# A change to a kernel

A Trainium2 kernel in raw Bass. Each change is traced through the code before it is run; then its result is given, and at the end why.

## The inputs

From the reference program:

~~~python
D_MODEL = 2048
BATCH = 1
SEQ = 256
DEPTH = 1
N_ATTN_HEADS = 8
ATTN_HEAD_DIM = 128
ATTN_WIDTH = N_ATTN_HEADS * ATTN_HEAD_DIM
Q_BLOCK = 128
LRU_WIDTH = D_MODEL // 2
LRU_BLOCKS = 8
LRU_BLOCK = LRU_WIDTH // LRU_BLOCKS
CONV_WIDTH = 4
LRU_C = 8.0
D_FF = ((8 * D_MODEL // 3 + 255) // 256) * 256
N_MOD = 9
EPS = 1e-6
IN_WIDTHS = (ATTN_WIDTH, ATTN_WIDTH, ATTN_WIDTH, LRU_WIDTH, LRU_WIDTH, D_MODEL, D_MODEL)
IN_TOTAL = sum(IN_WIDTHS)
IN_SPLITS = tuple(int(s) for s in np.cumsum(IN_WIDTHS)[:-1])
kernel_name = "hybrid_stickbreak_rglru_macaron_adaln"
_drawn_inputs = setup_inputs
def setup_inputs(seed: int = 0) -> dict:
    key = jax.random.key(seed)
    ks = jax.random.split(key, 24)
    f32 = jnp.float32
    def nrm(k, shape, std):
        return jax.random.normal(k, shape, f32) * std
    u = jax.random.uniform(ks[13], (DEPTH, LRU_WIDTH), f32, 0.9, 0.999)
    a0 = u ** (1.0 / LRU_C)
    lam = jnp.log(a0) - jnp.log1p(-a0)
    return {
        "x": nrm(ks[0], (BATCH, SEQ, D_MODEL), 1.0),
        "c": nrm(ks[1], (BATCH, D_MODEL), 1.0),
        "w_ada": nrm(ks[2], (DEPTH, D_MODEL, N_MOD * D_MODEL), 0.5 * D_MODEL ** -0.5),
        "b_ada": nrm(ks[3], (DEPTH, N_MOD * D_MODEL), 0.01),
        "norm_ffn1": 1.0 + nrm(ks[4], (DEPTH, D_MODEL), 0.01),
        "w_ffn1_in": nrm(ks[5], (DEPTH, D_MODEL, 2 * D_FF), D_MODEL ** -0.5),
        "w_ffn1_out": nrm(ks[6], (DEPTH, D_FF, D_MODEL), D_FF ** -0.5),
        "norm_mix": 1.0 + nrm(ks[7], (DEPTH, D_MODEL), 0.01),
        "w_in": nrm(ks[8], (DEPTH, D_MODEL, IN_TOTAL), D_MODEL ** -0.5),
        "conv_w": nrm(ks[9], (DEPTH, CONV_WIDTH, LRU_WIDTH), CONV_WIDTH ** -0.5),
        "conv_b": nrm(ks[10], (DEPTH, LRU_WIDTH), 0.01),
        "w_rg_gate": nrm(ks[11], (DEPTH, LRU_BLOCKS, LRU_BLOCK, LRU_BLOCK), LRU_BLOCK ** -0.5),
        "b_rg_gate": nrm(ks[12], (DEPTH, LRU_WIDTH), 0.01),
        "w_in_gate": nrm(ks[14], (DEPTH, LRU_BLOCKS, LRU_BLOCK, LRU_BLOCK), LRU_BLOCK ** -0.5),
        "b_in_gate": nrm(ks[15], (DEPTH, LRU_WIDTH), 0.01),
        "lru_lambda": lam,
        "w_branch_attn": nrm(ks[16], (DEPTH, ATTN_WIDTH, D_MODEL), ATTN_WIDTH ** -0.5),
        "w_branch_lru": nrm(ks[17], (DEPTH, LRU_WIDTH, D_MODEL), LRU_WIDTH ** -0.5),
        "w_out": nrm(ks[18], (DEPTH, D_MODEL, D_MODEL), D_MODEL ** -0.5),
        "norm_ffn2": 1.0 + nrm(ks[19], (DEPTH, D_MODEL), 0.01),
        "w_ffn2_in": nrm(ks[20], (DEPTH, D_MODEL, 2 * D_FF), D_MODEL ** -0.5),
        "w_ffn2_out": nrm(ks[21], (DEPTH, D_FF, D_MODEL), D_FF ** -0.5),
        "norm_final": 1.0 + nrm(ks[22], (D_MODEL,), 0.01),
    }
def setup_inputs(seed=0):
    import zlib
    import numpy as np
    out = dict(_drawn_inputs(seed))
    spreads = {}
    factors = {'b_ada': 5.525,
     'norm_ffn1': 8.0,
     'norm_mix': 8.0,
     'conv_b': 8.0,
     'w_rg_gate': 2.8,
     'b_rg_gate': 64.0,
     'b_in_gate': 59.212,
     'norm_ffn2': 56.606,
     'norm_final': 31.828}
    for name, (base, spread) in spreads.items():
        noise = np.random.default_rng([zlib.crc32(name.encode()), seed]).standard_normal(out[name].shape)
        drawn = base * np.exp(spread * noise) if base else spread * noise
        out[name] = __import__('jax').numpy.asarray(drawn.astype(out[name].dtype))
    for name, factor in factors.items():
        out[name] = (out[name] * factor).astype(out[name].dtype)
    return out
~~~

## The kernel

This version passes the check below. Parts that the changes do not touch are left out, as marked.

~~~python
from contextlib import ExitStack
import concourse.bass as bass
from concourse import mybir
ALU = mybir.AluOpType
ACT = mybir.ActivationFunctionType
AX = mybir.AxisListType
F32 = mybir.dt.float32
F32R = mybir.dt.float32r
BF16 = mybir.dt.bfloat16
P = 128
COLS = 512
RING = 4
JOB = 1024
MASKED = -1e30
def macaron_layer(nc, x, c, w_ada, b_ada, norm_ffn1, w_ffn1_in, w_ffn1_out, norm_mix, w_in,
# ... lines 16 to 18 left out
    D = x.shape[2]
    S = x.shape[1]
    TB = S // P
    KT = D // P
    FF = w_ffn1_out.shape[1]
    W = w_branch_attn.shape[1]
    HEADS = W // P
# ... lines 26 to 29 left out
    IN_SUBS = KT // 2
    PAIRS = FF // COLS
    OUT_SUBS = FF // P // 2
    BR_SUBS = HEADS // 2
    N_OUT = D // COLS
    PROJ = 10
    GATES = 2 * N_OUT
    G_FFN = [0, 0]
    G_MIX = PAIRS * 2 * IN_SUBS + N_OUT * OUT_SUBS
    G_GATES = G_MIX + PROJ * IN_SUBS
    G_BR = G_GATES + GATES * IN_SUBS
    G_OUT = G_BR + N_OUT * 2 * BR_SUBS
# ... lines 42 to 55 stand in the diff
        return mod * D + half * JOB
    def subs(w):
        return w[0].rearrange("(s q p) n -> s p q n", q=2, p=P)
    v_ffn_in = [subs(w_ffn1_in), subs(w_ffn2_in)]
    v_ffn_out = [subs(w_ffn1_out), subs(w_ffn2_out)]
    v_in, v_attn, v_lru, v_out = subs(w_in), subs(w_branch_attn), subs(w_branch_lru), subs(w_out)
    v_ada = w_ada[0].rearrange("(p k) n -> p k n", k=UNITS)
# ... lines 63 to 66 left out
    with ctx:
        def sb(name, shape, dt=F32):
            return ctx.enter_context(nc.sbuf_tensor(name, shape, dt))
        def sem(name):
            return ctx.enter_context(nc.semaphore(name))
        resid = sb("resid", [P, TB, D])
# ... lines 73 to 79 left out
        stage = sb("stage", [P, TB * COLS])
        tm = sb("tm", [P, TB * COLS])
# ... lines 82 to 88 left out
        colA = sb("colA", [P, 112])
        colB = sb("colB", [P, 96])
        mods = sb("mods", [P, 6, KT])
        ssq = sb("ssq", [P, TB, 4])
        stat = sb("stat", [P, 4, TB])
        sp = sb("sp", [P, 8, HEADS])
        rowsA, rowsB = mod_row[0:112, 0:P], mod_row[0:96, P:2 * P]
        GAIN, SHIFT = [0, 2, 4], [1, 3, 5]
        mod_at = {1: 0, 0: 1, 4: 2, 3: 3, 7: 4, 6: 5}
        def region(*tensors):
            with ExitStack() as r:
                return [r.enter_context(nc.sbuf_tensor(n, s, d)) for n, s, d in tensors]
        final_gain, = region(("final_gain", [P, D], F32))
        act_hi = sb("act_hi", [P, KT, S], F32R)
        act_lo = sb("act_lo", [P, KT, S], F32R)
        head_ring, head_acc, x_turned, xn_h = region(
            ("head_ring", [P, HEAD_RING, JOB], F32), ("head_acc", [P, 4, JOB], F32),
            ("x_turned", [P, KT, S], F32), ("xn_h", [P, TB, D], F32))
        xn, = region(("xn", [P, TB, D], F32))
# ... lines 108 to 118 left out
        hid_hi = sb("hid_hi", [P, FF // P, S], F32R)
        hid_lo = sb("hid_lo", [P, FF // P, S], F32R)
        ps = ctx.enter_context(nc.psum_tensor("ps", [P, 8, COLS], F32))
        w_gate_r = gate_row[:, 0:HEADS * P].rearrange("p (n d) -> p n d", n=HEADS)
        w_gate_i = gate_row[:, HEADS * P:].rearrange("p (n d) -> p n d", n=HEADS)
        A_NORM = [0, 16, 32]
        A_BIAS = {1: 48, 0: 64, 4: 80, 3: 96}
        B_TAP, B_CONVB, B_BR, B_BI, B_LAM = 0, 32, 40, 48, 56
        B_BIAS = {7: 64, 6: 80}
        SMALLS = len(A_NORM) + len(A_BIAS) + 5 + len(B_BIAS)
        def bias_cols(mod, half):
            t, at = (colA, A_BIAS[mod]) if mod in A_BIAS else (colB, B_BIAS[mod])
            return t[:, at + 8 * half:at + 8 * half + 8]
        small_landed = sem("small_landed")
        c_landed = sem("c_landed")
        x_landed = [sem(f"x_landed{t}") for t in range(TB)]
        head_landed = [sem(f"head_landed{i}") for i in range(HEAD_RING)]
        w_landed = [sem(f"w_landed{i}") for i in range(RING)]
# ... lines 137 to 143 left out
        sub_multiplied = sem("sub_multiplied")
        unit_added = sem("unit_added")
        acc_free = sem("acc_free")
        mods_made = sem("mods_made")
        pool_step = sem("pool_step")
# ... lines 149 to 154 stand in the diff
        squared = sem("squared")
        ms_ready = sem("ms_ready")
        rstd_ready = sem("rstd_ready")
        xn_ready = sem("xn_ready")
        xn_turned = sem("xn_turned")
        x_kept = sem("x_kept")
        y_ready = sem("y_ready")
        y_hi = sem("y_hi")
        y_lo = sem("y_lo")
        silu_done = sem("silu_done")
        tm_written = sem("tm_written")
        turned = sem("turned")
# ... lines 167 to 180 left out
        lam_abs = sem("lam_abs")
        lam_exp = sem("lam_exp")
# ... lines 183 to 194 left out
        out_ready = sem("out_ready")
        T_FFN = [0, PAIRS + 8 + N_OUT]
        T_MIX = PAIRS
        T_BR = PAIRS + 8
        L_FFN = [0, PAIRS + N_OUT]
# ... lines 200 to 205 stand in the diff
        def sqs(stage_no):
            return 8 * stage_no
        block = ctx.enter_context(nc.Block())
        @block.sync
        def _(sp_):
            def load_w(view, s, col, g, j, first=False):
                if not first:
                    sp_.wait_ge(lo_split, g - RING + 1)
                sp_.dma_start(w_raw[:, j % RING, :].rearrange("p (q n) -> p q n", q=2),
                              view[s, :, :, bass.ds(col, COLS)]).then_inc(w_landed[j % RING], 16)
            def load_unit(col, n, u, at=None):
                sp_.wait_ge(unit_added, n - 1)
                src = v_ada[:, u, bass.ds(col, JOB)] if at is None else \
                    v_ada[:, bass.ds(at, 1), bass.ds(col, JOB)].rearrange("p a n -> p (a n)")
                sp_.dma_start(ada_ring[:, u % 2, :], src).then_inc(ada_landed[u % 2], 16)
            def load_bias(job):
                mod, half = JOBS[job]
                sp_.dma_start(gate_row[0:1, half * JOB:(half + 1) * JOB],
                              v_bada[:, mod, half * JOB:(half + 1) * JOB]).then_inc(bias_landed, 16)
            sp_.dma_start(ccol[:, :], c[0].rearrange("(p k) -> p k", k=UNITS)).then_inc(c_landed, 16)
            x_v = x[0].rearrange("(t p) d -> t p d", p=P)
            for t in range(TB):
                sp_.dma_start(resid[:, t, :], x_v[t]).then_inc(x_landed[t], 16)
            smalls = [(rowsA[at:at + KT, :], src[0].rearrange("(k p) -> k p", p=P))
                      for at, src in zip(A_NORM, (norm_ffn1, norm_mix, norm_ffn2))]
            smalls += [(rowsA[at:at + KT, :], v_bada[0, mod, :].rearrange("(k p) -> k p", p=P))
                       for mod, at in A_BIAS.items()]
            smalls += [(rowsB[B_TAP:B_TAP + HEADS * TAPS, :], conv_w[0].rearrange("j (k p) -> (j k) p", p=P))]
            smalls += [(rowsB[at:at + HEADS, :], src[0].rearrange("(k p) -> k p", p=P))
                       for at, src in ((B_CONVB, conv_b), (B_BR, b_rg_gate), (B_BI, b_in_gate), (B_LAM, lru_lambda))]
# ... lines 236 to 268 stand in the diff
                if f == 0:
# ... lines 270 to 286 stand in the diff
                for j in range(IN_SUBS):
                    i = ch * IN_SUBS + j
                    load_w(v_in, j, proj_col[ch], G_MIX + i, i)
                    if i == 2 * RING:
                        sp_.wait_ge(resid_added, TB * N_OUT)
                        for dst, src in ((w_gate_r, w_rg_gate), (w_gate_i, w_in_gate)):
                            sp_.dma_start(dst, src[0].rearrange("n c d -> c n d")).then_inc(lru_w_landed, 16)
                    for u in units_after((i - IN_SUBS) % 32, 32) if ch in range(1, 9) else ():
                        job = job0_of["proj"] + (i - IN_SUBS) // 32
                        load_unit(job_col(job), UNITS_BEFORE + job * UNITS + u, u)
            sp_.wait_ge(gates_done, HEADS)
# ... lines 298 to 334 left out
            def step(ins):
                n_step[0] += 1
                ins.then_inc(pool_step, 1)
                pool.wait_ge(pool_step, n_step[0])
# ... lines 339 to 397 left out
        def _(act):
            def round_hi(g, j, first=False):
                act.wait_ge(w_landed[j % RING], (g - j) * (16 // RING) + 16 * (j // RING + 1))
                if not first:
                    act.wait_ge(sub_multiplied, g - RING + 1)
                act.copy(w_hi[:, j % RING, :], w_raw[:, j % RING, :]).then_inc(hi_rounded, 1)
# ... lines 404 to 408 left out
            def square_chunk(stage_no, n, r0):
                for t in range(TB):
                    act.wait_ge(resid_added, TB * (r0 + n) + t + 1)
                    square(stage_no, TB * n + t, t, n)
            def rstd(stage_no):
                act.wait_ge(ms_ready, stage_no + 1)
                act.activation(stat[:, 3, :], stat[:, 2, :], ACT.Sqrt).then_inc(rstd_ready, 1)
            def round_y(stage_no, q):
                act.wait_ge(y_ready, PIECES * stage_no + q + 1)
                act.copy(act_hi[:, 2 * q:2 * q + 2, :], y_space(q)).then_inc(y_hi, 1)
            def round_turned(dst, k, count):
                act.wait_ge(turned, count)
                act.copy(dst[:, bass.ds(k, 4), :], ps[:, 4:6, :].rearrange("p b (k s) -> p (b k) s", s=S)).then_inc(turn_hi, 1)
            act.wait_ge(c_landed, 16)
            act.activation(ccol[:, :], ccol[:, :], ACT.Silu).then_inc(c_ready, 1)
            for t in range(TB):
                act.wait_ge(x_landed[t], 16)
# ... lines 426 to 465 stand in the diff
                    round_hi(g + i, i)
                    if i == 4:
                        round_turned(hid_hi, 4 * (PAIRS - 1), t0 + PAIRS)
                    if j == 3 and n:
                        square_chunk(1 if f == 0 else 3, n - 1, R_FFN[f])
# ... lines 471 to 474 left out
            def behind_norm(g, r0, stage_no):
                for j in range(RING - 1):
                    round_hi(g + j, j)
                last_chunk(r0, stage_no)
                for q in range(3):
                    round_y(stage_no, q)
                round_hi(g + RING - 1, RING - 1)
                for q in range(3, PIECES):
                    round_y(stage_no, q)
                for j in range(RING, IN_SUBS):
                    round_hi(g + j, j)
            ffn(0)
            def lru_gate(b):
                act.wait_ge(gates_summed, b + 1)
                bank = ps[:, 6 + b % 2, :]
                act.activation(lru_r[:, b, :], bank[:, 0:S], ACT.Sigmoid, bias=colB[:, B_BR + b:B_BR + b + 1])
                act.activation(lru_i[:, b, :], bank[:, S:2 * S], ACT.Sigmoid,
                               bias=colB[:, B_BI + b:B_BI + b + 1]).then_inc(gates_done, 1)
# ... lines 493 to 576 left out
        def _(dve):
            n_step = [0]
            def step(ins, wait=True):
                n_step[0] += 1
                ins.then_inc(dve_step, 1)
                if wait:
                    dve.wait_ge(dve_step, n_step[0])
            def split_lo(g, j):
                dve.wait_ge(hi_rounded, g + 1)
                dve.tensor_tensor(w_lo[:, j % RING, :], w_raw[:, j % RING, :],
                                  w_hi[:, j % RING, :].bitcast(F32), ALU.subtract).then_inc(lo_split, 1)
            def add_unit(n, u, dst, src, landed, count, jobs_before=None):
                dve.wait_ge(landed, count)
                if u == 0:
                    if jobs_before is not None:
                        dve.wait_ge(acc_free, jobs_before + 1)
                    dve.tensor_scalar(dst, src, ccol[:, 0:1], None, ALU.mult).then_inc(unit_added, 1)
                else:
                    dve.wait_ge(unit_added, n)
                    dve.scalar_tensor_tensor(out=dst, in0=src, scalar=ccol[:, u:u + 1], in1=dst,
                                             op0=ALU.mult, op1=ALU.add).then_inc(unit_added, 1)
            def job_unit(job, u):
                add_unit(job * UNITS + (UNITS_BEFORE + u), u, acc[:, :], ada_ring[:, u % 2, :],
                         ada_landed[u % 2], job * (16 * UNITS // 2) + 16 * (u // 2 + 1), jobs_before=job)
            def job_unit_at(job, b, u):
                dve.wait_ge(ada_landed[u % 2], b * 32 + 16 * (job * UNITS // 2 + u // 2 + 1))
                dve.wait_ge(unit_added, b * 4 + (UNITS_BEFORE + job * UNITS + u))
                dve.scalar_tensor_tensor(out=acc[:, :], in0=ada_ring[:, u % 2, :], scalar=ccol[:, bass.ds(b * 4 + u, 1)],
                                         in1=acc[:, :], op0=ALU.mult, op1=ALU.add).then_inc(unit_added, 1)
            def mean_square(stage_no):
                dve.wait_ge(squared, sqs(stage_no + 1))
                step(dve.tensor_reduce(stat[:, 0, :], ssq[:, :, :], AX.X, ALU.add))
# ... lines 609 to 628 stand in the diff
                                            mods[:, SHIFT[stage_no], 2 * q + k:2 * q + k + 1], ALU.mult, ALU.add)
                ins.then_inc(y_ready, 1)
            def y_low(stage_no, q):
                dve.wait_ge(y_hi, PIECES * stage_no + q + 1)
                dve.tensor_tensor(act_lo[:, 2 * q:2 * q + 2, :], y_space(q),
                                  act_hi[:, 2 * q:2 * q + 2, :].bitcast(F32), ALU.subtract).then_inc(y_lo, 1)
            def split_turned(hi, lo, k, count):
                dve.wait_ge(turn_hi, count)
                dve.tensor_tensor(lo[:, bass.ds(k, 4), :], ps[:, 4:6, :].rearrange("p b (k s) -> p (b k) s", s=S),
                                  hi[:, bass.ds(k, 4), :].bitcast(F32), ALU.subtract).then_inc(turn_lo, 1)
            def add_resid(n, g_end, half):
                dve.wait_ge(sub_multiplied, g_end)
                for t in range(TB):
                    prod = stage[:, t * COLS:(t + 1) * COLS]
                    r = resid[:, t, n * COLS:(n + 1) * COLS]
                    step(dve.scalar_tensor_tensor(out=prod, in0=ps[:, 2 * (n % 2) + t, :], scalar=half,
# ... lines 645 to 651 stand in the diff
                dve.memset(sp[:, 2, :], 0.0).then_inc(cols_ready, 1)
# ... lines 653 to 658 stand in the diff
                step(dve.tensor_scalar(q_, e, 2.0, None, ALU.add))
                step(dve.reciprocal(s2, q_))
                step(dve.tensor_tensor(s1, e, s2, ALU.mult))
                step(dve.tensor_tensor(s2, s1, s1, ALU.mult))
                step(dve.tensor_scalar(pw, s2, 1.0 / 17.0, None, ALU.mult))
                for k in (15, 13, 11, 9, 7, 5, 3):
                    step(dve.scalar_tensor_tensor(out=pw, in0=pw, scalar=1.0 / k, in1=s2, op0=ALU.add, op1=ALU.mult))
                step(dve.scalar_tensor_tensor(out=pw, in0=pw, scalar=1.0, in1=s1, op0=ALU.add, op1=ALU.mult))
                step(dve.tensor_scalar(q_, lam, -1.0, 0.0, ALU.mult, ALU.max))
# ... lines 668 to 732 stand in the diff
                    split_lo(g + i, i)
                    if i == 2:
                        product(g, PAIRS * (f + 1))
                    if i == 4:
                        split_turned(hid_hi, hid_lo, 4 * (PAIRS - 1), l0 + PAIRS)
                    if j == 2 and n:
# ... lines 739 to 747 stand in the diff
                add_resid(N_OUT - 1, g, half)
# ... lines 749 to 760 stand in the diff
                        split_lo(g + RING - 1, RING - 1)
                for j in range(RING, IN_SUBS):
                    split_lo(g + j, j)
            ffn(0)
            def conv(b0):
                dve.wait_ge(turn_kept, 1 + b0 // 4)
                for tap in range(TAPS - 1, -1, -1):
                    back = TAPS - 1 - tap
                    for b in range(b0, b0 + 4):
                        w = colB[:, B_TAP + tap * HEADS + b:B_TAP + tap * HEADS + b + 1]
                        if back == 0:
                            ins = dve.tensor_scalar(xc[:, b, :], xr_t[:, b, :], w, colB[:, B_CONVB + b:B_CONVB + b + 1],
                                                    ALU.mult, ALU.add)
                        else:
                            ins = dve.scalar_tensor_tensor(out=xc[:, b, back:S], in0=xr_t[:, b, 0:S - back], scalar=w,
# ... lines 776 to 886 left out
                    split_turned(act_hi, act_lo, 4 * (N_OUT - 1), L_BR + N_OUT)
                if j == 2 and n:
                    if n == 1:
                        dve.wait_ge(mods_made, 12)
                    add_resid(n - 1, G_OUT + n * IN_SUBS, 1.0)
            ffn(1)
            add_resid(N_OUT - 1, G_FFN[1] + 2 * PAIRS * IN_SUBS + N_OUT * OUT_SUBS, 0.5)
            mean_square(3)
            dve.wait_ge(gain_landed, 16)
            for q in range(N_OUT):
                for t in range(TB):
                    r = resid[:, t, q * COLS:(q + 1) * COLS]
                    dve.scalar_tensor_tensor(out=r, in0=r, scalar=stat[:, 3, t:t + 1],
                                             in1=final_gain[:, q * COLS:(q + 1) * COLS],
                                             op0=ALU.mult, op1=ALU.mult).then_inc(out_ready, 1)
        @block.tensor
        def _(pe):
            def multiply(g, j, s, k, hi, lo, start, stop):
                pe.wait_ge(lo_split, g + 1)
                for q in range(2):
                    w_h = w_hi[:, j % RING, q * COLS:(q + 1) * COLS]
                    w_l = w_lo[:, j % RING, q * COLS:(q + 1) * COLS]
                    for t in range(TB):
                        x_h, x_l = (a[:, k + q, t * P:(t + 1) * P] for a in (hi, lo))
                        o = ps[:, s + t, :]
                        pe.matmul(o, x_h, w_h, start=(start and q == 0), stop=False)
                        pe.matmul(o, x_h, w_l, start=False, stop=False)
                        ins = pe.matmul(o, x_l, w_h, start=False, stop=(stop and q == 1))
                ins.then_inc(sub_multiplied, 1)
            def turn(src, bank, done, count=1):
                for k in range(4):
                    for t in range(TB):
                        at = k * S + t * P
                        ins = pe.transpose(ps[:, bank + at // COLS, at % COLS:at % COLS + P],
                                           src[:, t * COLS + k * P:t * COLS + (k + 1) * P], ident[:, :])
                ins.then_inc(done, count)
            def turn_xn(stage_no, src):
                for q in range(PIECES):
                    pe.wait_ge(xn_ready, PIECES * stage_no + q + 1)
                    for k in range(2):
                        for t in range(TB):
                            ins = pe.transpose(ps[:, q, k * S + t * P:k * S + (t + 1) * P],
                                               src[:, t, (2 * q + k) * P:(2 * q + k + 1) * P], ident[:, :])
                    ins.then_inc(xn_turned, 1)
            def first_chunk(g, stage_no, inner=None):
                for j in range(IN_SUBS):
                    pe.wait_ge(y_lo, PIECES * stage_no + j + 1)
# ... lines 934 to 966 stand in the diff
                g += IN_SUBS
                for i in range(N_OUT * OUT_SUBS):
                    n, j = divmod(i, OUT_SUBS)
                    if i == 0:
                        pe.wait_ge(silu_done, PAIRS * (f + 1))
                        pe.wait_ge(turn_lo, l0 + PAIRS - 1)
                    if j == 0 and n >= 2:
                        pe.wait_ge(resid_added, TB * (R_FFN[f] + n - 1))
                    if i == OUT_SUBS - 2:
                        pe.wait_ge(turn_lo, l0 + PAIRS)
                    multiply(g + i, i, 2 * (n % 2), 2 * j, hid_hi, hid_lo, j == 0, j == OUT_SUBS - 1)
                    if i == 1:
                        pe.wait_ge(tm_written, t0 + PAIRS)
# ... lines 980 to 1079 left out
~~~

## The check

Each version is built for the chip and then run in the instruction-level simulator with its race detector on. The run must end, and the outputs must be finite and agree with the reference within bounds. A version can fail by a data race, a semaphore race, a deadlock, NaN or inf, wrong values, a read of memory that it has not written, or a refusal by the build. The simulator fills memory that was never written with NaN and refuses most reads of bytes that still belong to an earlier tile.

## Change 1, to the kernel above

~~~diff
--- before.py
+++ after.py
@@ -42,14 +42,21 @@
     G_FFN[1] = G_OUT + N_OUT * IN_SUBS
     assert all(g % RING == 0 for g in (G_MIX, G_GATES, G_BR, G_OUT, G_FFN[1]))
     UNITS = KT
-    HEAD_JOBS = [(1, 0), (0, 0), (1, 1), (0, 1)]
     JOBS = [(2, 0), (2, 1), (3, 0), (3, 1), (4, 0), (4, 1), (6, 0), (6, 1), (7, 0), (7, 1),
             (5, 0), (5, 1), (8, 0), (8, 1)]
-    UNITS_BEFORE = len(HEAD_JOBS) * UNITS
+    UNITS_BEFORE = N_OUT * UNITS
     HEAD_RING = 8
-    LOOP_JOBS = 5
+    LOOP_JOBS = (PAIRS - 3) // 2
+    HEAD_CHUNKS = [(0, 6), (FF, 2), (COLS, 0)]
+    HEAD_SUBS = 2 * len(HEAD_CHUNKS)
+    LOAD_BEHIND = [6, 8, 10, 12, 16, 18]
+    SPLIT_BEHIND = [8, 10, 12, 14, 20, 22]
+    assert PAIRS % 2 == 1 and (HEAD_SUBS * N_OUT) % RING == 0
+    def head_subs(behind, q, u):
+        return [HEAD_SUBS * o + i for o in range(q + 1) if o < N_OUT
+                for i, at in enumerate(behind) if at == UNITS * (q - o) + u]
     def units_after(j, window):
-        step = {32: 1.75, 28: 1.5, 24: 1.25}[window]
+        step = {32: 1.75, 24: 1.25}[window]
         return [u for u in range(UNITS) if int(u * step) == j]
     def job_col(job):
         mod, half = JOBS[job]
@@ -149,6 +156,7 @@
         consts_made = sem("consts_made")
         dve_step = sem("dve_step")
         c_ready = sem("c_ready")
+        head_mods = sem("head_mods")
         rows_turned = sem("rows_turned")
         cols_ready = sem("cols_ready")
         job_summed = sem("job_summed")
@@ -200,6 +208,9 @@
         L_BR = PAIRS
         R_FFN, R_OUT = [0, 2 * N_OUT], N_OUT
         job0_of = {"ffn_out": LOOP_JOBS, "proj": 8, "br": 11, "ffn2": 12}
+        OUT_JOBS = 8 - LOOP_JOBS
+        REST = (IN_SUBS + N_OUT * OUT_SUBS) // OUT_JOBS
+        assert REST * OUT_JOBS == IN_SUBS + N_OUT * OUT_SUBS
         PIECES = IN_SUBS
         def y_space(q):
             return (stage, tm)[q // 2 % 2][:, (q % 2) * 2 * S:(q % 2 + 1) * 2 * S].rearrange("p (k s) -> p k s", s=S)
@@ -236,33 +247,45 @@
             smalls += [(rowsB[at:at + KT, :], v_bada[0, mod, :].rearrange("(k p) -> k p", p=P))
                        for mod, at in B_BIAS.items()]
             assert len(smalls) == SMALLS
-            for job, (mod, half) in enumerate(HEAD_JOBS):
+            def head_weights(q, u):
+                for g in head_subs(LOAD_BEHIND, q, u):
+                    o, i = divmod(g, HEAD_SUBS)
+                    load_w(v_ffn_in[0], 2 * o + i % 2, HEAD_CHUNKS[i // 2][0], g, g, first=(g < RING))
+            v_ada1 = w_ada[0].rearrange("(p k) (m d) -> p k m d", k=UNITS, m=9)
+            for q in range(N_OUT):
                 for u in range(UNITS):
-                    n = job * UNITS + u
+                    n = q * UNITS + u
                     if n >= HEAD_RING:
                         sp_.wait_ge(unit_added, n - HEAD_RING + 1)
-                    sp_.dma_start(head_ring[:, n % HEAD_RING, :],
-                                  v_ada[:, u, mod * D + half * JOB:mod * D + (half + 1) * JOB])\
-                       .then_inc(head_landed[n % HEAD_RING], 16)
-                    if n < SMALLS:
-                        sp_.dma_start(*smalls[n]).then_inc(small_landed, 16)
+                    sp_.dma_start(head_ring[:, n % HEAD_RING, :].rearrange("p (m d) -> p m d", m=2),
+                                  v_ada1[:, u, 0:2, q * COLS:(q + 1) * COLS]).then_inc(head_landed[n % HEAD_RING], 16)
+                    for i in range(2 * n, min(2 * n + 2, SMALLS)):
+                        sp_.dma_start(*smalls[i]).then_inc(small_landed, 16)
+                    head_weights(q, u)
+            for u in range(UNITS):
+                head_weights(N_OUT, u)
             def ffn(f):
                 g0 = G_FFN[f]
-                for j in range(IN_SUBS):
-                    load_w(v_ffn_in[f], j, 0, g0 + j, j, first=(g0 + j < RING))
                 if f == 0:
                     load_bias(0)
                     load_bias(1)
                 else:
+                    for j in range(IN_SUBS):
+                        load_w(v_ffn_in[f], j, 0, g0 + j, j)
                     sp_.wait_ge(resid_added, TB * (R_OUT + N_OUT))
                     load_bias(12)
                     load_bias(13)
+                    for j in range(2 * IN_SUBS):
+                        load_w(v_ffn_in[f], j % IN_SUBS, (FF, COLS)[j // IN_SUBS], g0 + IN_SUBS + j, j)
+                for j in range(2 * IN_SUBS):
+                    load_w(v_ffn_in[f], j % IN_SUBS, (FF + COLS, 2 * COLS)[j // IN_SUBS],
+                           g0 + 3 * IN_SUBS + j, j)
                 def pairs(lo, hi, job0):
                     with sp_.Fori(lo, hi) as b:
                         for j in range(4 * IN_SUBS):
                             ch = j // IN_SUBS
-                            col = b * (2 * COLS) + [FF, COLS, FF + COLS, 2 * COLS][ch]
-                            load_w(v_ffn_in[f], j % IN_SUBS, col, g0 + IN_SUBS + b * (4 * IN_SUBS) + j, j)
+                            col = b * (2 * COLS) + [FF + 2 * COLS, 3 * COLS, FF + 3 * COLS, 4 * COLS][ch]
+                            load_w(v_ffn_in[f], j % IN_SUBS, col, g0 + 5 * IN_SUBS + b * (4 * IN_SUBS) + j, j)
                             if job0 is not None:
                                 for u in units_after(j, 32):
                                     load_unit(b * JOB + job_col(job0), b * UNITS + UNITS_BEFORE + job0 * UNITS + u, u)
@@ -270,17 +293,17 @@
                     pairs(0, LOOP_JOBS, 0)
                 else:
                     pairs(0, 2, job0_of["ffn2"])
-                    pairs(2, 5, None)
+                    pairs(2, LOOP_JOBS, None)
                 g = g0 + IN_SUBS * (2 * PAIRS - 1)
-                for j in range(IN_SUBS):
-                    load_w(v_ffn_in[f], j, FF + (PAIRS - 1) * COLS, g + j, j)
-                g += IN_SUBS
-                for i in range(N_OUT * OUT_SUBS):
-                    n, j = divmod(i, OUT_SUBS)
-                    load_w(v_ffn_out[f], j, n * COLS, g + i, i)
-                    if f == 0 and i < 3 * 28:
-                        job = job0_of["ffn_out"] + i // 28
-                        for u in units_after(i % 28, 28):
+                for i in range(IN_SUBS + N_OUT * OUT_SUBS):
+                    if i < IN_SUBS:
+                        load_w(v_ffn_in[f], i, FF + (PAIRS - 1) * COLS, g + i, i)
+                    else:
+                        n, j = divmod(i - IN_SUBS, OUT_SUBS)
+                        load_w(v_ffn_out[f], j, n * COLS, g + i, i)
+                    if f == 0:
+                        job = job0_of["ffn_out"] + i // REST
+                        for u in units_after(i % REST, REST):
                             load_unit(job_col(job), UNITS_BEFORE + job * UNITS + u, u)
             ffn(0)
             for ch in range(PROJ):
@@ -426,40 +449,66 @@
                 for n in range(4):
                     square(0, 4 * t + n, t, n)
             rstd(0)
-            for q in range(PIECES):
-                act.wait_ge(xn_turned, q + 1)
-                act.copy(x_turned[:, 2 * q:2 * q + 2, :], ps[:, q, :].rearrange("p (k s) -> p k s", s=S)).then_inc(x_kept, 1)
+            for q in range(PIECES + 1):
+                if q < PIECES:
+                    for t in range(TB):
+                        ins = act.activation(xn_h[:, t, 2 * q * P:2 * (q + 1) * P], resid[:, t, 2 * q * P:2 * (q + 1) * P],
+                                             ACT.Copy, scale=stat[:, 3, t:t + 1])
+                    ins.then_inc(xn_ready, 1)
+                if q:
+                    act.wait_ge(xn_turned, q)
+                    act.copy(x_turned[:, 2 * q - 2:2 * q, :],
+                             ps[:, q - 1, :].rearrange("p (k s) -> p k s", s=S)).then_inc(x_kept, 1)
             act.wait_ge(lam_abs, 1)
             act.activation(sp[:, 1, :], sp[:, 0, :], ACT.Exp, scale=-1.0).then_inc(lam_exp, 1)
+            act.wait_ge(x_kept, PIECES)
+            for o in range(N_OUT):
+                for i in range(RING):
+                    round_hi(HEAD_SUBS * o + i, HEAD_SUBS * o + i, first=(o == 0))
+                act.wait_ge(head_mods, o + 1)
+                for q in (2 * o, 2 * o + 1):
+                    if q >= 4:
+                        act.wait_ge(y_lo, q - 3)
+                    for k in range(2):
+                        at = 2 * q + k
+                        ins = act.activation(y_space(q)[:, k, :], x_turned[:, at, :], ACT.Identity,
+                                             scale=mods[:, GAIN[0], at:at + 1], bias=mods[:, SHIFT[0], at:at + 1])
+                    ins.then_inc(y_ready, 1)
+                    round_y(0, q)
+                for i in range(RING, HEAD_SUBS):
+                    round_hi(HEAD_SUBS * o + i, HEAD_SUBS * o + i)
             def ffn(f):
                 g0, t0 = G_FFN[f], T_FFN[f]
-                if f == 0:
-                    for j in range(RING):
-                        round_hi(g0 + j, j, first=True)
-                    for q in range(PIECES):
-                        round_y(0, q)
-                    for j in range(RING, IN_SUBS):
-                        round_hi(g0 + j, j)
-                else:
-                    behind_norm(g0, R_OUT, 2)
-                def silu(g, n):
+                def silu(g, bank=0):
                     act.wait_ge(sub_multiplied, g)
-                    act.activation(stage[:, :], ps[:, 0:2, :], ACT.Silu).then_inc(silu_done, 1)
-                with act.Fori(0, PAIRS - 1) as i:
+                    act.activation(stage[:, :], ps[:, bank:bank + 2, :], ACT.Silu).then_inc(silu_done, 1)
+                def pair(i, carried=False):
                     g = g0 + IN_SUBS + i * (2 * IN_SUBS)
                     for j in range(IN_SUBS):
                         round_hi(g + j, j)
                         if j == 2:
-                            silu(g, i)
+                            if carried:
+                                act.wait_ge(tm_written, 1)
+                            silu(g)
+                        if carried and j == 4:
+                            round_turned(hid_hi, 0, 1)
                     for j in range(IN_SUBS, 2 * IN_SUBS):
                         round_hi(g + j, j)
                         if j == IN_SUBS + 4:
                             round_turned(hid_hi, i * 4, t0 + 1 + i)
+                if f == 0:
+                    silu(HEAD_SUBS * N_OUT - 4, bank=HEAD_CHUNKS[0][1])
+                else:
+                    behind_norm(g0, R_OUT, 2)
+                    pair(0)
+                pair(1, carried=(f == 0))
+                with act.Fori(2, PAIRS - 1) as i:
+                    pair(i)
                 g = g0 + IN_SUBS * (2 * PAIRS - 1)
                 for j in range(IN_SUBS):
                     round_hi(g + j, j)
                     if j == 2:
-                        silu(g, PAIRS - 1)
+                        silu(g)
                 g += IN_SUBS
                 for i in range(N_OUT * OUT_SUBS):
                     n, j = divmod(i, OUT_SUBS)
@@ -609,20 +658,16 @@
                 step(dve.tensor_scalar(stat[:, 1, :], stat[:, 0, :], 1.0 / D, EPS, ALU.mult, ALU.add))
                 dve.reciprocal(stat[:, 2, :], stat[:, 1, :]).then_inc(ms_ready, 1)
                 dve.wait_ge(rstd_ready, stage_no + 1)
-            def norm_piece(stage_no, q, dst):
+            def norm_piece(stage_no, q):
                 cols = slice(q * 2 * P, (q + 1) * 2 * P)
                 for t in range(TB):
-                    ins = dve.tensor_scalar(dst[:, t, cols], resid[:, t, cols], stat[:, 3, t:t + 1], None, ALU.mult)
+                    ins = dve.tensor_scalar(xn[:, t, cols], resid[:, t, cols], stat[:, 3, t:t + 1], None, ALU.mult)
                 ins.then_inc(xn_ready, 1)
             def y_piece(stage_no, q):
                 if q >= 4:
                     dve.wait_ge(y_lo, PIECES * stage_no + q - 3)
-                if stage_no == 0:
-                    src = x_turned[:, 2 * q:2 * q + 2, :]
-                    dve.wait_ge(x_kept, PIECES)
-                else:
-                    src = ps[:, q, :].rearrange("p (k s) -> p k s", s=S)
-                    dve.wait_ge(xn_turned, PIECES * stage_no + q + 1)
+                src = ps[:, q, :].rearrange("p (k s) -> p k s", s=S)
+                dve.wait_ge(xn_turned, PIECES * stage_no + q + 1)
                 for k in range(2):
                     ins = dve.tensor_scalar(y_space(q)[:, k, :], src[:, k, :],
                                             mods[:, GAIN[stage_no], 2 * q + k:2 * q + k + 1],
@@ -645,7 +690,7 @@
                                                   in1=gate_row[:, n * COLS:(n + 1) * COLS],
                                                   op0=ALU.mult, op1=ALU.mult))
                     dve.tensor_tensor(r, r, prod, ALU.add).then_inc(resid_added, 1)
-            def parameters():
+            def columns():
                 dve.wait_ge(rows_turned, 1)
                 step(dve.tensor_copy(colA[:, :], ps[:, 0, 0:112]), wait=False)
                 step(dve.tensor_copy(colB[:, :], ps[:, 0, 128:224]))
@@ -653,6 +698,8 @@
                 lam = colB[:, B_LAM:B_LAM + HEADS]
                 dve.scalar_tensor_tensor(out=sp[:, 0, :], in0=lam, scalar=-1.0, in1=lam,
                                          op0=ALU.mult, op1=ALU.max).then_inc(lam_abs, 1)
+            def decay_rates():
+                lam = colB[:, B_LAM:B_LAM + HEADS]
                 dve.wait_ge(lam_exp, 1)
                 e, s1, s2, pw, q_ = sp[:, 1, :], sp[:, 3, :], sp[:, 4, :], sp[:, 5, :], sp[:, 2, :]
                 dve.wait_ge(cols_ready, 1)
@@ -668,65 +715,81 @@
                 step(dve.scalar_tensor_tensor(out=pw, in0=pw, scalar=2.0, in1=q_, op0=ALU.mult, op1=ALU.add))
                 step(dve.tensor_scalar(sp[:, 6, :], pw, 8.0, None, ALU.mult), wait=False)
                 step(dve.tensor_scalar(sp[:, 7, :], pw, -8.0, None, ALU.mult))
-            mean_square(0)
-            for q in range(PIECES):
-                norm_piece(0, q, xn_h)
+            def head_cols(o):
+                dve.wait_ge(job_summed, o + 1)
+                shift, gain = (mods[:, m, 4 * o:4 * o + 4] for m in (SHIFT[0], GAIN[0]))
+                bias = {mod: bias_cols(mod, o // 2)[:, 4 * (o % 2):4 * (o % 2) + 4] for mod in (0, 1)}
+                step(dve.tensor_tensor(gain, ps[:, 4, 8 * o + 4:8 * o + 8], bias[1], ALU.add), wait=False)
+                step(dve.tensor_tensor(shift, ps[:, 4, 8 * o:8 * o + 4], bias[0], ALU.add))
+                dve.scalar_tensor_tensor(out=gain, in0=gain, scalar=1.0, in1=colA[:, A_NORM[0] + 4 * o:A_NORM[0] + 4 * o + 4],
+                                         op0=ALU.add, op1=ALU.mult).then_inc(head_mods, 1)
+            def behind_unit(q, u):
+                n = q * UNITS + u
+                if n == 3:
+                    mean_square(0)
+                if n == UNITS - 2:
+                    columns()
+                if n == 2 * UNITS:
+                    decay_rates()
+                if q and u == 0:
+                    head_cols(q - 1)
+                if q and u in (2, 3):
+                    y_low(0, 2 * (q - 1) + u - 2)
+                for g in head_subs(SPLIT_BEHIND, q, u):
+                    split_lo(g, g)
             dve.wait_ge(c_ready, 1)
-            for job, (mod, half) in enumerate(HEAD_JOBS):
+            for q in range(N_OUT):
                 for u in range(UNITS):
-                    n = job * UNITS + u
-                    add_unit(n, u, head_acc[:, job, :], head_ring[:, n % HEAD_RING, :],
+                    n = q * UNITS + u
+                    add_unit(n, u, head_acc[:, q, :], head_ring[:, n % HEAD_RING, :],
                              head_landed[n % HEAD_RING], 16 * (n // HEAD_RING + 1))
-                    if n == 2 * UNITS:
-                        parameters()
-            for job, (mod, half) in enumerate(HEAD_JOBS):
-                dve.wait_ge(job_summed, job + 1)
-                col = mods[:, mod_at[mod], 8 * half:8 * half + 8]
-                step(dve.tensor_tensor(col, ps[:, job, 0:8], bias_cols(mod, half), ALU.add))
-                if mod == 1:
-                    g = colA[:, A_NORM[0] + 8 * half:A_NORM[0] + 8 * half + 8]
-                    step(dve.scalar_tensor_tensor(out=col, in0=col, scalar=1.0, in1=g, op0=ALU.add, op1=ALU.mult))
-            for j in range(RING):
-                split_lo(j, j)
-            for q in range(PIECES + 1):
-                if q < PIECES:
-                    y_piece(0, q)
-                if q:
-                    y_low(0, q - 1)
+                    behind_unit(q, u)
+            for u in range(UNITS):
+                behind_unit(N_OUT, u)
             def ffn(f):
                 g0, t0, l0 = G_FFN[f], T_FFN[f], L_FFN[f]
-                if f == 0:
-                    for j in range(RING, IN_SUBS):
-                        split_lo(g0 + j, j)
-                else:
-                    behind_norm(g0, 1.0, 2)
                 def product(g, count):
                     dve.wait_ge(silu_done, count)
                     dve.wait_ge(sub_multiplied, g)
                     dve.tensor_tensor(tm[:, :].rearrange("p (t n) -> p t n", t=TB), ps[:, 2:4, :],
                                       stage[:, :].rearrange("p (t n) -> p t n", t=TB), ALU.mult).then_inc(tm_written, 1)
+                def pair(i, j, carried=False):
+                    g = g0 + IN_SUBS + i * (2 * IN_SUBS)
+                    split_lo(g + j, j)
+                    if carried and j == 1:
+                        product(HEAD_SUBS * N_OUT - 2, 1)
+                    if carried and j == 5:
+                        split_turned(hid_hi, hid_lo, 0, 1)
+                    if j == IN_SUBS + 2:
+                        product(g + IN_SUBS, PAIRS * f + 1 + i)
+                    if j == IN_SUBS + 4:
+                        split_turned(hid_hi, hid_lo, i * 4, l0 + 1 + i)
                 def pairs(lo, hi, job0):
                     with dve.Fori(lo, hi) as b:
-                        g = g0 + IN_SUBS + b * (4 * IN_SUBS)
                         for j in range(4 * IN_SUBS):
-                            split_lo(g + j, j)
-                            half = j // (2 * IN_SUBS)
-                            jj = j % (2 * IN_SUBS)
-                            if jj == IN_SUBS + 2:
-                                product(g + (2 * half + 1) * IN_SUBS, PAIRS * f + b * 2 + half + 1)
-                            if jj == IN_SUBS + 4:
-                                split_turned(hid_hi, hid_lo, b * 8 + 4 * half, l0 + 1 + half + b * 2)
+                            pair(b * 2 + (2 + j // (2 * IN_SUBS)), j % (2 * IN_SUBS))
                             if job0 is not None:
                                 for u in units_after(j, 32):
                                     job_unit(b + job0, u)
+                if f:
+                    behind_norm(g0, 1.0, 2)
+                    for j in range(2 * IN_SUBS):
+                        pair(0, j)
+                for j in range(2 * IN_SUBS):
+                    pair(1, j, carried=(f == 0))
                 if f == 0:
                     pairs(0, LOOP_JOBS, 0)
                 else:
                     pairs(0, 2, job0_of["ffn2"])
-                    pairs(2, 5, None)
+                    pairs(2, LOOP_JOBS, None)
+                def rest_units(i):
+                    if f == 0:
+                        for u in units_after(i % REST, REST):
+                            job_unit(job0_of["ffn_out"] + i // REST, u)
                 g = g0 + IN_SUBS * (2 * PAIRS - 1)
                 for j in range(IN_SUBS):
                     split_lo(g + j, j)
+                    rest_units(j)
                 g += IN_SUBS
                 for i in range(N_OUT * OUT_SUBS):
                     n, j = divmod(i, OUT_SUBS)
@@ -739,9 +802,7 @@
                         if n == 1:
                             dve.wait_ge(mods_made, 2 if f == 0 else len(JOBS))
                         add_resid(n - 1, g + n * OUT_SUBS, 0.5)
-                    if f == 0 and i < 3 * 28:
-                        for u in units_after(i % 28, 28):
-                            job_unit(job0_of["ffn_out"] + i // 28, u)
+                    rest_units(IN_SUBS + i)
             def behind_norm(g, half, stage_no):
                 for j in range(RING - 1):
                     split_lo(g + j, j)
@@ -749,12 +810,12 @@
                 mean_square(stage_no)
                 dve.wait_ge(mods_made, (6, 10)[stage_no - 1])
                 for q in range(3):
-                    norm_piece(stage_no, q, xn)
+                    norm_piece(stage_no, q)
                 for q in range(PIECES + 1):
                     if q < PIECES:
                         y_piece(stage_no, q)
                     if q + 3 < PIECES:
-                        norm_piece(stage_no, q + 3, xn)
+                        norm_piece(stage_no, q + 3)
                     if q:
                         y_low(stage_no, q - 1)
                     if q == 3:
@@ -934,33 +995,46 @@
                     multiply(g + j, j, 0, 2 * j, act_hi, act_lo, j == 0, j == IN_SUBS - 1)
             pe.wait_ge(consts_made, 2)
             turn_xn(0, xn_h)
-            pe.wait_ge(x_kept, PIECES)
+            pe.wait_ge(x_kept, 1)
             pe.wait_ge(small_landed, 16 * SMALLS)
             pe.transpose(ps[:, 0, 0:112], rowsA, ident[0:112, 0:112])
             pe.transpose(ps[:, 0, 128:224], rowsB, ident[0:96, 0:96]).then_inc(rows_turned, 1)
-            pe.wait_ge(consts_made, 7)
+            pe.wait_ge(x_kept, PIECES)
             pe.wait_ge(cols_ready, 1)
-            for job in range(len(HEAD_JOBS)):
-                pe.wait_ge(unit_added, (job + 1) * UNITS)
+            for o in range(N_OUT):
+                pe.wait_ge(unit_added, (o + 1) * UNITS)
                 for b in range(8):
-                    ins = pe.matmul(ps[:, job, b:b + 1], head_acc[:, job, b * P:(b + 1) * P],
+                    ins = pe.matmul(ps[:, 4, 8 * o + b:8 * o + b + 1], head_acc[:, o, b * P:(b + 1) * P],
                                     ones[:, :], start=True, stop=True)
                 ins.then_inc(job_summed, 1)
+                for i in range(HEAD_SUBS):
+                    g, k = HEAD_SUBS * o + i, 2 * o + i % 2
+                    if i < 2:
+                        pe.wait_ge(y_lo, k + 1)
+                    multiply(g, g, HEAD_CHUNKS[i // 2][1], 2 * k, act_hi, act_lo, k == 0, k == PIECES - 1)
             def ffn(f):
                 g0, t0, l0 = G_FFN[f], T_FFN[f], L_FFN[f]
-                if f:
-                    turn_xn(2, xn)
-                first_chunk(g0, 2 * f)
-                with pe.Fori(0, PAIRS - 1) as i:
+                def pair(i, carried=False):
                     g = g0 + IN_SUBS + i * (2 * IN_SUBS)
+                    if carried:
+                        pe.wait_ge(tm_written, 1)
                     for j in range(IN_SUBS):
                         multiply(g + j, j, 2, 2 * j, act_hi, act_lo, j == 0, j == IN_SUBS - 1)
+                        if carried and j == 0:
+                            turn(tm, 4, turned)
                     pe.wait_ge(silu_done, PAIRS * f + 1 + i)
                     for j in range(IN_SUBS):
                         multiply(g + IN_SUBS + j, j, 0, 2 * j, act_hi, act_lo, j == 0, j == IN_SUBS - 1)
                         if j == 1:
                             pe.wait_ge(tm_written, t0 + 1 + i)
                             turn(tm, 4, turned)
+                if f:
+                    turn_xn(2, xn)
+                    first_chunk(g0, 2)
+                    pair(0)
+                pair(1, carried=(f == 0))
+                with pe.Fori(2, PAIRS - 1) as i:
+                    pair(i)
                 g = g0 + IN_SUBS * (2 * PAIRS - 1)
                 for j in range(IN_SUBS):
                     multiply(g + j, j, 2, 2 * j, act_hi, act_lo, j == 0, j == IN_SUBS - 1)
~~~

### Trace

1. Hunks in order.
 - Constants: `HEAD_JOBS` goes; `HEAD_CHUNKS`, `HEAD_SUBS`=6, `LOAD_BEHIND`, `SPLIT_BEHIND`, `head_subs` come; `LOOP_JOBS` becomes (11-3)//2=4.
 - New semaphore `head_mods`; `OUT_JOBS`=4, `REST`=(8+88)/4=24.
 - Sync: `head_ring` slots hold 512 columns of mods 0 and 1; two smalls per unit; weights g=0..23 are loaded among and behind the units.
 - ACT: `xn_h` scaling, the y pieces and the rounding of g=0..23 move here; silu of chunk 0 reads banks 6-7; `pair(1, carried)` is peeled.
 - DVE: `parameters` splits into `columns` and `decay_rates`; `head_cols`, `behind_unit` are new.
 - PE: row transposes wait for `x_kept` 1; `consts_made` 7 is dropped; job sums go to bank 4; the head multiplies go to banks 6, 2 and 0.

2. Numbering. D=2048, S=256, TB=2, FF=5632, PAIRS=11, IN_SUBS=8, OUT_SUBS=22. The head covers g=0..23 and the peeled pair g=24..39. `pairs` starts at 40+32b, b=0..3, ending at 167. The last up chunk is at 8*21=168..175, and `ffn_out` starts at 176. `pair(i)` uses 8+16i, which gives 24 for i=1 and 40 for i=2. These agree. `units_after` in window 24 ends at int(15*1.25)=18, so all 16 units fall inside.

3. Can the head deadlock? Loads of g=0..5 follow units 6, 8, 10, 12, 16, 18; splits follow 8, 10, 12, 14, 20, 22. Load g=4 waits `lo_split`>=1, given behind unit 8. ACT rounds 0..3, then waits `head_mods` 1. `head_cols(0)` runs behind unit 16 and needs `job_summed` 1, which needs `unit_added` 16 and PE's earlier waits, `x_kept` 8 and `cols_ready` 1 among them. `y_low` 0 and 1 run behind units 18 and 19. PE multiplies g=0 on `y_lo` 1, freeing `round_hi(4)` (`sub_multiplied`>=1), needed by the split behind unit 20. Middle trip: load g=8 at n=26 waits `lo_split` 5, given behind unit 20. Last trip: loads 22 and 23 come at (4,0) and (4,2), splits at (4,4) and (4,6). Every wait points backwards, so there is no cycle.

4. Are the modulation columns right? Source `v_ada1[:, u, 0:2, q*COLS:(q+1)*COLS]` puts shift in the first 512 of `head_acc[:, q, :]` and scale in the next 512. Matmul columns 8o..8o+3 are shift, 8o+4..8o+7 scale, as `head_cols` reads them. `bias_cols(mod, o//2)` sliced at 4*(o%2) matches. The two `step` calls end in a wait covering both, and the last write of gain raises `head_mods` itself, so shift and gain are complete when `head_mods` rises.

5. Does DVE's read of bank 4 meet a PE write? Job o+1 waits `unit_added` (o+2)*16, whose last units follow `head_cols(o)` on DVE, and the reads there are waited out by `step`. The next writer after job 3 is `turn(tm, 4, turned)`, behind `tm_written` 1. Bank 0 for the row transposes is released by `x_kept` 1, since ACT's first copy is bank 0's reader. Closed.

6. ACT's new y pieces. They read `x_turned`, which ACT itself wrote; `act.wait_ge(x_kept, PIECES)` precedes them. `round_y` reads `y_space(q)`, also written by ACT, behind `act.wait_ge(y_ready, ...)`. Reuse of `y_space` from q=4 waits `y_lo` q-3. Each ACT write that ACT reads back here has a semaphore wait.

7. The moved `xn_h` scaling. The old writer was DVE's `norm_piece(0, q, xn_h)`, run after `mean_square(0)`, whose last line is `dve.wait_ge(rstd_ready, stage_no + 1)`. That wait ordered ACT's write of `stat[:, 3, :]` before the read. Now ACT executes `rstd(0)`, which ends in `act.activation(stat[:, 3, :], stat[:, 2, :], ACT.Sqrt).then_inc(rstd_ready, 1)`. Its next instruction, at q=0, t=0, is `act.activation(xn_h[:, t, ...], resid[:, t, ...], ACT.Copy, scale=stat[:, 3, t:t + 1])`. Is there an `act.wait_ge(rstd_ready, 1)` between them? Neither `rstd` nor the loop has one. The wait before the Sqrt, `ms_ready`, concerns its input only.

8. Does ACT's strict FIFO close it? The Trainium skill's VectorE page states that the pipeline drain does not make a same-engine read-after-write safe, and reports a ScalarE accumulator output used as the next op's `scale` operand being read stale when no semaphore separates the two. A Sqrt output is not an accumulator output, but it is the same shape of hazard: a [P,1] operand read directly behind its writer. FIFO fixes issue, not visibility of the write. For q=0 the only other waits on ACT come later (`xn_turned` 1 at q=1), after both t trips of q=0 and of q=1 have been issued. So the write of `stat[:, 3, :]` and the reads of `stat[:, 3, 0:1]` and `stat[:, 3, 1:2]` are unordered on every schedule.

9. The dropped `pe.wait_ge(consts_made, 7)`. The head matmuls read `ones`; only `consts_made` 2 remains. Which of the seven increments belongs to `ones` stands in left-out lines, so nothing is concluded.

10. Remaining hand-over. Silu of chunk 0 waits `sub_multiplied` 20: g=18,19 finish banks 6-7. `product(22, 1)` needs g=20,21, which finish banks 2-3. `pair(1)` on PE waits `tm_written` 1 before overwriting bank 2. ACT's carried silu waits the same before rewriting `stage`. `hid_lo[:, 0:4]` may overlay head buffers, but every head reader has signalled before `turned` 1. Fine.

11. Weighing. Numbering, queue order, banks and the carried pair hold. The moved normalisation lost the `rstd_ready` wait that the DVE version had, and it is met early, before any weight is multiplied. It is certain on every schedule, whereas the `ones` question rests on unseen lines. The forecast is a data race on `stat[:, 3, :]` between ACT's Sqrt and ACT's scaled copy.

Verdict before the run: it fails with a data race (chance of passing: 10 in 100).

### Result

The version failed with a data race.

~~~text
RaceCondition: Single-core race (core 0)
READ(stat) without proper synchronization with prior op WRITE(stat) which is Activation instruction #10, but this READ is only synchronized with Activation instructions through #9.
Prior Instruction I-2869 : ACT Activation wait:S[ms_ready]>=1 out=[dt.float32@stat_set+6:[[8, 128], [1, 2]]] in=[dt.float32@stat_set+4:[[8, 128], [1, 2]], 0, 1, 0] func=ActivationFunctionType.Sqrt  update:S[rstd_ready]++1
Current Instruction I-2870 : ACT Activation out=[dt.float32@xn_h_set:[[4096, 128], [1, 256]]] in=[dt.float32@resid_set:[[4096, 128], [1, 256]], 0, dt.float32@stat_set+6:[[8, 128], [1, 1]], 0] func=ActivationFunctionType.Copy 
~~~

## Trying a fix

Steps 7 and 8 found this fault. I-2869 is the Sqrt writing `stat[:, 3, :]` and is Activation instruction #10; I-2870 is the first `xn_h` copy, whose scale reads `stat_set+6` but is synchronized only through #9. ACT lacks a wait for `rstd_ready` 1 between them.

~~~diff
--- before.py
+++ after.py
@@ -450,4 +450,5 @@
                     square(0, 4 * t + n, t, n)
             rstd(0)
+            act.wait_ge(rstd_ready, 1)
             for q in range(PIECES + 1):
                 if q < PIECES:
~~~

The wait holds all sixteen scaled copies until the Sqrt has completed. The Sqrt itself raises `rstd_ready` and needs only `ms_ready` 1, which DVE signals before its own wait, so no cycle arises. Later increments come from the same engine after this wait. The main remaining risk is the dropped wait for `consts_made` 7: `ones` may be made after the first two increments, which the first race would have hidden. Buffer overlays on left-out lines are a smaller risk. Chance of passing: 72 in 100.

The patched version deadlocked.

~~~text
DeadlockException: Deadlock detected!
simulate(): machine quiescent with 7 timeline(s) still parked — deadlock:
  Core 0: DVE waits for ACT, ACT waits for DVE.
  The program has branches, so an instruction said to be still to come may never run.
  Core 0: DVE is stuck at I-4873 (TensorTensor, kernel.py:636): hi_rounded (Sem122) is 0 and must be >= 1. ACT I-2907 (TensorCopy, kernel.py:426) would add 1, but comes 2 instructions after I-2904, where ACT is stuck; 463 more instructions would add to it.
  Core 0: ACT is stuck at I-2904 (Activation, kernel.py:464): lam_abs (Sem162) is 0 and must be >= 1. DVE I-4901 (TensorScalarPtr, kernel.py:700) would add 1, but comes 18 instructions after I-4873, where DVE is stuck.
[cut]
~~~

### A second try, on top of the first

The race on `stat` is gone and a deadlock that it hid now shows. DVE is in `split_lo(0, 0)`, placed behind unit 8 by `SPLIT_BEHIND`, and waits `hi_rounded` 1. ACT is at `lam_abs` 1, ahead of the rounding copy I-2907. `lam_abs` comes from `columns()`, which `behind_unit` runs at n = UNITS - 2 = 14, so each waits for the other. The message is cut. The change put the head splits before `columns()` but left ACT's `lam_abs` wait before its head rounding. Only the rounding of g=0..3 must precede that wait: split 3 follows `columns()` behind unit 14, and `decay_rates()` takes `lam_exp` behind unit 32. Moving the Exp between those roundings and `head_mods` supplies this. PE also lost `consts_made` 7 before reading `ones`; likely `ones` comes after the first two constants, so that wait returns.

~~~diff
--- before.py
+++ after.py
@@ -461,10 +461,11 @@
                     act.copy(x_turned[:, 2 * q - 2:2 * q, :],
                              ps[:, q - 1, :].rearrange("p (k s) -> p k s", s=S)).then_inc(x_kept, 1)
-            act.wait_ge(lam_abs, 1)
-            act.activation(sp[:, 1, :], sp[:, 0, :], ACT.Exp, scale=-1.0).then_inc(lam_exp, 1)
             act.wait_ge(x_kept, PIECES)
             for o in range(N_OUT):
                 for i in range(RING):
                     round_hi(HEAD_SUBS * o + i, HEAD_SUBS * o + i, first=(o == 0))
+                if o == 0:
+                    act.wait_ge(lam_abs, 1)
+                    act.activation(sp[:, 1, :], sp[:, 0, :], ACT.Exp, scale=-1.0).then_inc(lam_exp, 1)
                 act.wait_ge(head_mods, o + 1)
                 for q in (2 * o, 2 * o + 1):
@@ -1002,4 +1003,5 @@
             pe.transpose(ps[:, 0, 128:224], rowsB, ident[0:96, 0:96]).then_inc(rows_turned, 1)
             pe.wait_ge(x_kept, PIECES)
+            pe.wait_ge(consts_made, 7)
             pe.wait_ge(cols_ready, 1)
             for o in range(N_OUT):
~~~

ACT now rounds g=0..3 without needing `columns()`, so DVE passes units 8 to 14 and raises `lam_abs`. Then `head_mods` 1 behind unit 16 and `y_low` behind units 18 and 19 let PE free slot 0 for g=4, split behind unit 20; later blocks repeat this. The restored constants wait stands where the passing kernel had it and likely depends on nothing new. The head and the peeled pair have not yet run to their end, so a fault in left-out overlays remains possible. Chance of passing: 77 in 100.

The patched version passed the check.

The run confirms both ACT edits together, though not on a chip. They cure both faults and give up no part of the change. `consts_made` 7 rests on left-out lines; it puts back a wait that the change dropped and adds order no run shows to be needed. "Only the rounding of g=0..3 must precede that wait" is false: g=0..2 suffice, since split 3 follows `columns()`. For the same reason the change put only splits 0 to 2, not all the head splits, before `columns()`. Running `columns()` behind unit 7 would be another place, untested.

## Why change 1 failed

Two rules decide the case. The first, from the first message, is that queue order on ACT does not count as synchronization for a read after a write. Before the change DVE did the scaling, behind `dve.wait_ge(rstd_ready, stage_no + 1)` at the end of `mean_square(0)`. A wait on the same semaphore is a real cure, since the increment sits on the Sqrt itself.

The second is that a wait must not stand in an engine's queue ahead of work that the signalling engine needs before it can signal. Before the change the first splits came after all head units, and `parameters()` had raised `lam_abs` long before them, so ACT could take the Exp before any rounding.

A chip could be harmed by the race too, though this kernel was not run on one: the Trainium skill's VectorE page reports a ScalarE accumulator output read stale as the next op's `scale`. A Sqrt output in that place is a close neighbour of the measured case, not the same one.

The trace in hindsight. The forecast was right, by the right cause, and steps 7 and 8 decided it. Step 3 is false where it says that every wait points backwards, and so is step 11 where it says that the queue order holds: step 3 took ACT straight to its first roundings and left out the `lam_abs` wait in front of them. The second run showed the resulting deadlock, which the race had hidden. The numbers of the trace stand. Recounted: head weights g=0..23, `pair(1)` from 24, `pairs` 40 to 167, last up chunk 168 to 175, `ffn_out` from 176, load 8 at unit 26 waiting for `lo_split` 5; all hold. Step 9 rested on left-out lines and concluded nothing. The runs leave that doubt open, since the patched version passed with `consts_made` 7 put back and no run reported a fault on `ones`. Step 10's remark on overlays of `hid_lo` also rests partly on left-out lines.

To carry over. When an operation moves to the engine that produces one of its operands, check that a semaphore wait or an explicit drain on that engine stands between producer and consumer, because the wait that protected the old engine does not move with it. When work moves ahead in one queue, list every wait that stands before its counterpart in the other queue.
